# A change to a kernel

A Trainium2 kernel in raw Bass. Each change is traced through the code before it is run; then its result is given, and at the end why.

## The inputs

From the reference program:

~~~python
D_MODEL = 1024
BATCH = 1
SEQ = 256
DEPTH = 2
CHUNK = 64
N_MIXERS = 2
D_FF = 256 * ((8 * D_MODEL // 3 + 255) // 256)
RMS_EPS = 1e-6
L2_EPS = 1e-6
SC_WIDTH = 3
GDN_HEAD_DIM = 128
GDN_K_HEADS = D_MODEL // 128
GDN_V_HEADS = 2 * GDN_K_HEADS
GDN_KEY_DIM = GDN_K_HEADS * GDN_HEAD_DIM
GDN_VAL_DIM = GDN_V_HEADS * GDN_HEAD_DIM
GDN_CONV_WIDTH = 4
GDN_CONV_DIM = 2 * GDN_KEY_DIM + GDN_VAL_DIM
GDN_IN_DIM = GDN_CONV_DIM + GDN_VAL_DIM + 2 * GDN_V_HEADS
N_SC_LAYERS = (DEPTH + 1) // 2
N_GDN_LAYERS = DEPTH // 2
N_NORMS = 6
DEPTH_2 = 1
NSA_HEADS = 8
NSA_KV_HEADS = 2
NSA_HEAD_DIM = 64
NSA_GROUP = NSA_HEADS // NSA_KV_HEADS
NSA_WIDTH = NSA_HEADS * NSA_HEAD_DIM
CMP_BLOCK = 32
CMP_STRIDE = 16
SLC_BLOCK = 64
SLC_TOPK = 16
WINDOW = 512
Q_BLOCK = 128
FORCE_SCORE = 1e4
NEG_INF = -1e30
RWKV_HEADS = 8
RWKV_HEAD_DIM = 64
RWKV_WIDTH = RWKV_HEADS * RWKV_HEAD_DIM
DECAY_RANK = 64
ICLR_RANK = 64
VRES_RANK = 32
GATE_RANK = 128
LNX_EPS = 1e-5 * RWKV_HEAD_DIM
EPS = 1e-6
def setup_inputs(seed=0):
    out = dict(first_inputs(seed))
    for name, value in second_inputs(seed + 1).items():
        if name != "x":
            out[name + "_2"] = value
    return out
def setup_inputs(seed=0):
    import zlib
    import numpy as np
    out = dict(_drawn_inputs(seed))
    spreads = {}
    factors = {'gdn_dt_bias': 53.976,
     'gdn_norm_w': 4.634,
     'qk_gain_2': 8.0,
     'cmp_pe_2': 7.28,
     'rwkv_w_up_2': 4.495,
     'rwkv_k_k_2': 34.162,
     'rwkv_k_a_2': 3.441,
     'rwkv_ln_w_2': 3.864,
     'rwkv_ln_b_2': 23.71,
     'gdn_a_log': 8.0}
    for name, (base, spread) in spreads.items():
        noise = np.random.default_rng([zlib.crc32(name.encode()), seed]).standard_normal(out[name].shape)
        drawn = base * np.exp(spread * noise) if base else spread * noise
        out[name] = __import__('jax').numpy.asarray(drawn.astype(out[name].dtype))
    for name, factor in factors.items():
        out[name] = (out[name] * factor).astype(out[name].dtype)
    return out
~~~

## The kernel

This version passes the check below. Parts that the changes do not touch are left out, as marked.

~~~python
from contextlib import ExitStack
import numpy as np
import concourse.bass as bass
from concourse import mybir
F32 = mybir.dt.float32
F32R = mybir.dt.float32r
ALU = mybir.AluOpType
ACT = mybir.ActivationFunctionType
AX = mybir.AxisListType
P = 128
SEQ = 256
TB = SEQ // P
# ... lines 13 to 20 left out
ROWS = 2
RAWS, HIGHS = 10, 6
AHEAD = HIGHS - 1
GW = 512
def column_rows(ins):
    def rows(ap):
# ... lines 27 to 43 left out
def weight_groups(ins):
    g = []
    def halves(name, w, off, step, n, piece, k):
# ... lines 47 to 49 left out
        at = off
# ... lines 51 to 74 left out
    for name, at, n in (("low", 1536, 256), ("k", 512, 512), ("r", 0, 512), ("v", 1024, 512)):
# ... lines 76 to 85 left out
MIX_ORDER = {
# ... lines 87 to 117 left out
    "dve": [
# ... lines 119 to 126 left out
        ("nm", 2, 1, 0), ("nm", 2, 1, 1), ("inv", 2), ("coef", 2), ("P", 2, 0, 0), ("P", 2, 0, 1),
        ("P", 2, 1, 0), ("P", 2), "lw", ("cs", 0), ("cs", 1), ("sm", 3, 0), ("sm", 3, 1), ("nm", 3, 0, 0),
        ("nm", 3, 0, 1), ("nm", 3, 1, 0), ("nm", 3, 1, 1), ("cs", 2), ("cs", 3), "csp", ("inv", 3),
        ("coef", 3), ("P", 3, 0, 0), ("P", 3, 0, 1), ("P", 3, 1, 0), ("P", 3), ("shifted", 4), ("sm", 4, 0),
        ("sm", 4, 1), ("nm", 4, 0, 0), ("nm", 4, 0, 1), ("nm", 4, 1, 0), ("nm", 4, 1, 1), ("shifted", 6),
        ("inv", 4), ("coef", 4), ("P", 4, 0, 0), ("P", 4, 0, 1), ("P", 4, 1, 0), ("P", 4), ("shifted", 0),
        ("sm", 5, 0), ("sm", 5, 1), ("nm", 5, 0, 0), ("nm", 5, 0, 1), ("nm", 5, 1, 0), ("nm", 5, 1, 1),
        ("shifted", 2), ("inv", 5), ("coef", 5), ("P", 5, 0, 0), ("P", 5, 0, 1), ("P", 5, 1, 0), ("P", 5),
        "kmx", "rt", ("sm", 6, 0), ("sm", 6, 1), ("nm", 6, 0, 0), ("nm", 6, 0, 1), ("nm", 6, 1, 0),
        ("nm", 6, 1, 1), ("shifted", 8), "krnx", ("inv", 6), ("coef", 6), ("P", 6, 0, 0), ("P", 6, 0, 1),
        ("P", 6, 1, 0), ("P", 6), ("kkn", 0), ("sm", 7, 0), ("sm", 7, 1), ("nm", 7, 0, 0), ("nm", 7, 0, 1),
        ("nm", 7, 1, 0), ("nm", 7, 1, 1), ("kkn", 1), "bb", ("inv", 7), ("coef", 7), ("P", 7, 0, 0),
        ("P", 7, 0, 1), ("P", 7, 1, 0), ("P", 7), ("shifted", 10), ("ka1", 0), ("ka1", 1), ("ka1", 2),
        ("ka1", 3), "al", "kp", "be", ("rk", 0), ("rk", 1), ("rk", 2), ("rk", 3), "ka", "cwl", ("bonus", 0),
        ("bonus", 1), ("A", 1, 0), ("A", 1, 1), ("G1", 0, 0), ("G1", 0, 1), ("G1", 1, 0), ("G1", 1, 1),
# ... lines 142 to 155 left out
def build(nc, ins, out, stages):
    groups = weight_groups(ins)
    groups = [g for g in groups if g[0].rsplit("_", 1)[0] in stages or g[0] in stages]
    tiles = []
    tiles_of = [[] for _ in groups]
    def add_tiles(gi, k0, k1):
        rows = groups[gi][4] if groups[gi][3] < GW // 4 and len(groups[gi][2]) == 1 else ROWS
        for k in range(k0, k1, rows):
            tiles_of[gi].append(len(tiles))
            tiles.append((gi, k, min(rows, k1 - k)))
# ... lines 166 to 184 left out
    with ctx:
        def sb(name, shape, dt=F32):
            return ctx.enter_context(nc.sbuf_tensor(name, shape, dt))
        def at(name, shape, off, dt=F32):
# ... lines 189 to 206 left out
        ident = sb("ident", [P, P])
# ... lines 208 to 238 left out
        acc0, acc1, tr, aux = ([p[:, i, :] for i in range(2)] for p in pairs)
# ... lines 240 to 286 left out
        class Carve:
            def __init__(self, start, size):
                self.at, self.end = start, start + size
# ... lines 290 to 298 left out
        sums = [c(f"sums{i}", [4, SEQ]) for i in range(2)]
        rb = c("rb", [SEQ])
        place, earlier, count = [], [], [0] * 6
# ... lines 302 to 345 left out
        def load(sp, t):
# ... lines 347 to 357 left out
            rows = w.rearrange("(k p) c -> p k c", p=P)[:, k0:k0 + kn, :]
            for h in range(2):
                if len(cols) == 2:
                    sp.dma_start(dst[:, :, h * piece:(h + 1) * piece], rows[:, :, cols[h]:cols[h] + piece]).then_inc(landed[t % RAWS], 16)
                else:
                    ks = slice(h * kn // 2, (h + 1) * kn // 2)
                    sp.dma_start(dst[:, ks, :], rows[:, ks, cols[0]:cols[0] + n]).then_inc(landed[t % RAWS], 16)
# ... lines 365 to 388 left out
        def tile_products(pe, t, tb, xa, xb, before=None):
# ... lines 390 to 411 left out
        def products(pe, gi, xa, xb, before=None, at_=None, then=None, at2=None, then2=None):
# ... lines 413 to 419 left out
        def turned_products(pe, gi, two, then={}, second_pair=None):
            k = groups[gi][4]
            for i, t in enumerate(tiles_of[gi]):
# ... lines 423 to 426 left out
                for c in range(4):
# ... lines 428 to 430 left out
                    for kk in range(kn):
                        cols = slice(kk * GW + c * P, kk * GW + (c + 1) * P)
                        nc.tensor.matmul(o, high[t % HIGHS][:, cols], xhl[:, k0 + kk, :, :].rearrange("p two t -> p (two t)"), start=(k0 + kk == 0), stop=False)
                    for kk in range(kn):
                        cols = slice(kk * GW + c * P, kk * GW + (c + 1) * P)
# ... lines 436 to 454 left out
        def last_products(pe, gi, s, xa, xb, before=None, then={}, skip=0):
# ... lines 456 to 472 left out
        def keep_clock(pe, count, bank=aux[1]):
            for _ in range(count):
                nc.tensor.matmul(bank[:, 0:P], ident[:, :], ones[:, :], start=True, stop=True)
        def turn_x(pe, s, tb, h):
# ... lines 477 to 482 left out
            for i in range(4):
                mm = nc.tensor.transpose(tr[u % 2][:, i * P:(i + 1) * P], res[:, tb, (4 * h + i) * P:(4 * h + i + 1) * P], ident[:, :])
# ... lines 485 to 633 left out
        def transpose_prod(pe, gi, u):
# ... lines 635 to 637 left out
            for c in range(2):
                for tb in range(TB):
                    mm = nc.tensor.transpose(tr[u % 2][:, c * SEQ + tb * P:c * SEQ + (tb + 1) * P],
                                             prod[gi % 2][tb][:, c * P:(c + 1) * P], ident[:, :])
# ... lines 642 to 651 left out
        def hidden_low(dve, g, u, hhc):
            dve.wait_ge(hh_ready, hhc + g + 1)
            fh, fl = (x[:, :, :].rearrange("p c t -> p (c t)") for x in (hh, hl))
            s = slice(g * 512, (g + 1) * 512)
            nc.vector.tensor_tensor(fl[:, s], tr[u % 2][:, :], fh[:, s].bitcast(F32), ALU.subtract).then_inc(tr_free[u % 2], 1)
        FG = FC // 2
        class Ffn:
            factor, half_first = 0.5, False
            def __init__(self, name, g0, vector):
                self.name, self.g0, self.gain = name, g0, vector
                self.up, self.out = first[name + "_up"], first[name + "_down"]
                self.head = self.up
                self.n, self.norm, self.sil, self.hhc = plan["pre"], plan["post"], plan["sil"], plan["hhc"]
                self.norm_unit = plan["unit"]
                self.unit = plan["unit"] + DC // 2
                self.unscaled = plan["ffn"]
                plan["ffn"] += 1
                plan["pre"] += 1
                plan["post"] += 1
                plan["unit"] += DC // 2 + (2 if self.n else 4)
                plan["sil"] += 2
                plan["hhc"] += 1
# ... lines 674 to 679 left out
            def factors_pe(self, pe):
# ... lines 681 to 683 left out
                for tb in range(TB):
                    mm = nc.tensor.transpose(tr[u % 2][:, tb * P:(tb + 1) * P], prs[:, tb:tb + 1].broadcast_to([P, P]), ident[:, :])
# ... lines 686 to 805 left out
        class ShortConv:
            factor, half_first, unscaled = 1.0, True, None
            def __init__(self):
                self.cv, self.b, self.out = first["sc_cv"], first["sc_b"], first["sc_out"]
                self.head = self.cv
                self.n, self.norm = plan["pre"], plan["post"]
                self.norm_unit = plan["unit"]
                self.unit = plan["unit"] + DC // 2
                plan["pre"] += 1
                plan["post"] += 1
                self.sil = plan["sil"]
                plan["sil"] += 8
                plan["unit"] += DC // 2 + 4 + 4
                self.g0 = lambda c: vcol("norm_g", 2 * DC + c)
            def sp(self, sp):
                gain_sp(sp, self.norm, ins["norm_g"][0, 3, :])
            def turn_y(self, pe, v):
# ... lines 823 to 827 left out
                for c in range(2):
                    for tb in range(TB):
                        mm = nc.tensor.transpose(
                            tr[u % 2][:, c * SEQ + tb * P:c * SEQ + (tb + 1) * P],
                            prod[(self.b + g) % 2][tb][:, (2 * h + c) * P:(2 * h + c + 1) * P], ident[:, :])
# ... lines 833 to 921 left out
                self.y_dve(dve, 0)
                self.y_dve(dve, 1)
                stream_dve(dve, self.b + 1)
                low_to(dve, tiles_of[self.out][1] + AHEAD)
                self.y_dve(dve, 2)
                self.y_dve(dve, 3)
                between_dve(dve, self, nxt)
            def pool(self, pool, nxt):
                for u in range(4):
                    pool.wait_ge(sc_hh, u + 1)
                    nc.gpsimd.tensor_tensor(hl[:, 2 * u:2 * u + 2, :].rearrange("p c t -> p (c t)"), y_fm[u % 2],
                                            hh[:, 2 * u:2 * u + 2, :].rearrange("p c t -> p (c t)").bitcast(F32),
                                            ALU.subtract).then_inc(sc_hl, 1)
                between_pool(pool, self, nxt)
        def g1(i, n):
            return lambda c: vcol("norm_g", (6 * i + n) * DC + c)
        class Inverse:
            def __init__(self, tag, parts, levels, A, U, T, X, bt, bx):
                self.parts, self.levels, self.A, self.U, self.T, self.X, self.bt, self.bx = parts, levels, A, U, T, X, bt, bx
                self.identity = sem(tag + "_identity")
                self.x_psum = sem(tag + "_x_psum")
                self.x_ready = sem(tag + "_x_ready")
                self.u_psum = sem(tag + "_u_psum")
                self.t_psum = sem(tag + "_t_psum")
                self.u_ready = sem(tag + "_u_ready")
                self.t_ready = sem(tag + "_t_ready")
            def nth(self, r, l, h, levels):
                return len(self.parts) * (r * levels + l) + h + 1
            def all_done(self, r):
                return 2 * len(self.parts) * self.levels * (r + 1)
            def second(self, m, l):
                return m.rearrange("p j (k two b) -> p j k two b", two=2, b=1 << l)[:, :, :, 1, :]
            def tiles(self, h):
                for i, j in enumerate(self.parts[h]):
                    for f in range(2):
                        yield i, j, f, slice(64 * f, 64 * f + 64), slice(64 * (i % 2), 64 * (i % 2) + 64)
            def pool(self, pool, r):
                U = self.U(r)
                nc.gpsimd.tensor_copy(U[:, :, :], eye[:, :].unsqueeze(1).broadcast_to([P, U.shape[1], 64])).then_inc(self.identity, 1)
            def turned_bank(self, h, i):
                return self.bt[h][i // 8], i % 8 * 64
            def start_pe(self, pe, r, h):
                A = self.A(r)
                for i, j, f, rows, _ in self.tiles(h):
                    bank, o = self.turned_bank(h, i)
                    mm = nc.tensor.matmul(bank[rows, o:o + 64], A[rows, j, rows], ident[rows, rows], start=True, stop=True)
                mm.then_inc(self.x_psum, 1)
            def turn_pe(self, U, h):
# ... lines 970 to 976 stand in the diff
                pe.wait_ge(self.u_ready, 2 * self.nth(r, l - 1, h, self.levels))
                self.turn_pe(U, h).then_inc(self.t_psum, 1)
                for i, j, f, rows, turned in self.tiles(h):
                    mm = nc.tensor.matmul(self.bx[h][f][turned, i // 2 * 32:(i // 2 + 1) * 32], A[rows, j, rows], self.second(U[:, :, :], l)[rows, j], start=True, stop=True)
                mm.then_inc(self.x_psum, 1)
            def u_pe(self, pe, r, l, h):
                pe.wait_ge(self.x_ready, 2 * self.nth(r, l, h, self.levels))
                pe.wait_ge(self.t_ready, self.nth(r, l - 1, h, self.levels - 1))
                for i, j, f, rows, turned in self.tiles(h):
                    mm = nc.tensor.matmul(self.bx[h][i % 2][rows, 256 + i // 2 * 32:256 + (i // 2 + 1) * 32], self.T[turned, j // 2, f, :],
                                          self.X[turned, f, j // 2, :], start=True, stop=True)
                mm.then_inc(self.u_psum, 1)
            def t_act(self, act, r, l, h):
                p = self.parts[h]
                act.wait_ge(self.t_psum, self.nth(r, l - 1, h, self.levels - 1))
                for i in range(0, len(p), 8):
                    n = min(8, len(p) - i)
                    x = nc.scalar.activation(self.T[:, p[i] // 2:(p[i] + n) // 2].rearrange("p j f c -> p (j f c)"), self.bt[h][i // 8][:, 0:n * 64], ACT.Copy)
                x.then_inc(self.t_ready, 1)
            def x_dve(self, dve, r, l, h):
                p = self.parts[h]
                n = len(p) // 2
                mask = lvmask[:, l, :].unsqueeze(1).broadcast_to([P, n, 32])
                dve.wait_ge(self.x_psum, self.nth(r, l, h, self.levels))
                for f in range(2):
                    nc.vector.tensor_tensor(self.X[:, f, p[0] // 2:p[0] // 2 + n, :], self.bx[h][f][:, 0:n * 32].rearrange("p (j c) -> p j c", j=n), mask,
                                            ALU.mult).then_inc(self.x_ready, 1)
            def u_dve(self, dve, r, l, h):
                p, b = self.parts[h], 1 << l
                n = len(p) // 2
                dve.wait_ge(self.u_psum, self.nth(r, l - 1, h, self.levels - 1))
                for q in range(2):
                    u = self.second(self.U(r)[:, p[0] + q:p[-1] + 1:2, :], l)
                    d = self.bx[h][q][:, 256:256 + n * 32].rearrange("p (j k b) -> p j k b", j=n, b=b)
                    nc.vector.tensor_tensor(u, u, d, ALU.subtract).then_inc(self.u_ready, 1)
            def start_dve(self, dve, r, h):
                p = self.parts[h]
                n = len(p) // 2
                dve.wait_ge(self.x_psum, self.nth(r, 0, h, self.levels))
                for q in range(2):
                    for i in range(0, len(p), 8):
                        m = min(8, len(p) - i) // 2
                        x = nc.vector.tensor_tensor(self.X[:, q, p[i] // 2:p[i] // 2 + m, :],
                                                    self.bt[h][i // 8][:, 0:m * 128].rearrange("p (j q c) -> p j q c", q=2, c=64)[:, :, q, 1:64:2],
# ... lines 1021 to 1023 left out
                dve.wait_ge(self.x_ready, 2 * self.nth(r, 0, h, self.levels))
                for q in range(2):
                    u = self.U(r)[:, p[0] + q:p[-1] + 1:2, 1:64:2]
                    nc.vector.tensor_tensor(u, u, self.X[:, q, p[0] // 2:p[0] // 2 + n, :], ALU.subtract).then_inc(self.u_ready, 1)
        class GatedDelta:
# ... lines 1029 to 1041 left out
            def __init__(self):
# ... lines 1043 to 1075 left out
                self.A = [c(f"gdn_A{i}", [8, P]) for i in range(2)]
                self.T, self.X, self.X6 = c("gdn_T", [4, 2, 64]), c("gdn_X", [2, 4, 32]), c("gdn_X6", [4, 64])
# ... lines 1078 to 1089 left out
                self.U = c("gdn_U", [8, P])
# ... lines 1091 to 1155 left out
                self.inv = Inverse("gdn_inv", (range(8),), 6, lambda r: self.A[r % 2], lambda r: self.Uc[r % 2], self.T, self.X,
# ... lines 1157 to 1188 left out
            def turn_gates_pe(self, pe):
# ... lines 1190 to 1193 left out
                for tb in range(TB):
                    mm = nc.tensor.transpose(aux[1][:, 64 + tb * n:64 + (tb + 1) * n], self.sq[0][0:n, tb * P:(tb + 1) * P],
                                             ident[0:n, 0:n])
# ... lines 1197 to 1241 left out
            def pairs_pe(self, pe, s):
                if s < 8:
# ... lines 1244 to 1248 left out
                    for c in range(2):
                        for tb in range(TB):
                            mm = nc.tensor.transpose(tr[u % 2][:, c * SEQ + tb * P:c * SEQ + (tb + 1) * P],
                                                     prod[s // 2 % 2][tb][:, (2 * (s % 2) + c) * P:(2 * (s % 2) + c + 1) * P], ident[:, :])
                    mm.then_inc(tr_ready, 1)
                if s >= 2:
# ... lines 1255 to 1262 left out
                    for tb in range(TB):
                        for c in range(2):
                            mm = nc.tensor.transpose(self.back_bank(p)[:, tb * 256 + c * P:tb * 256 + (c + 1) * P],
                                                     self.channels(p)[:, c, tb * P:(tb + 1) * P], ident[:, :])
# ... lines 1267 to 1277 left out
            def back_act(self, act, p):
                bank = self.back_bank(p)
# ... lines 1280 to 1282 left out
                nc.scalar.activation(self.sq[p % 2][:, :], bank[:, :], ACT.Square).then_inc(self.g_sq_ready, 1)
                if p >= 4:
                    nc.scalar.activation(self.kt[:, :, 2 * (p - 4):2 * (p - 4) + 2, :], bank[:, :].rearrange("p (t c d) -> p t c d", t=TB, c=2),
# ... lines 1286 to 1301 left out
            def norms_dve(self, dve, p):
                dst, B = (self.s_qs, p) if p < 4 else (self.s_ks, p - 4)
                heads, vheads = slice(2 * B, 2 * B + 2), slice(4 * B, 4 * B + 4)
                dve.wait_ge(self.g_sq_ready, p + 1)
                nc.vector.tensor_reduce(dst[:, :, heads], self.sq[p % 2][:, :].rearrange("p (t c d) -> p t c d", t=TB, c=2), AX.X,
# ... lines 1307 to 1330 left out
            def value_in_pe(self, pe, s):
# ... lines 1332 to 1340 left out
                for c in range(2):
                    for tb in range(TB):
                        mm = nc.tensor.transpose(banks[2][:, c * SEQ + tb * P:c * SEQ + (tb + 1) * P],
                                                 prod[s // 2 % 2][tb][:, (2 * (s % 2) + c) * P:(2 * (s % 2) + c + 1) * P], ident[:, :])
# ... lines 1345 to 1365 left out
            def value_back_pe(self, pe, s):
                pe.wait_ge(self.g_silu, s + 1)
                for tb in range(TB):
                    for c in range(2):
                        mm = nc.tensor.transpose(banks[2][:, tb * 256 + c * P:tb * 256 + (c + 1) * P],
                                                 self.cv[s % 2][:, c * SEQ + tb * P:c * SEQ + (tb + 1) * P], ident[:, :])
# ... lines 1372 to 1543 left out
            def pool(self, pool, nxt):
                self.spread_pool(pool, 0)
                self.inv.pool(pool, 0)
                self.mask_pool(pool, 0)
                self.key_root_pool(pool)
                for R in range(self.NB + 1):
                    if R + 1 < self.NB:
# ... lines 1551 to 1554 left out
                        self.inv.pool(pool, R + 1)
# ... lines 1556 to 1610 left out
            def inverse_pe(self, pe, B, i):
                if i == 0:
# ... lines 1613 to 1617 left out
                    self.inv.start_pe(pe, B, 0)
                elif i < 11:
                    (self.inv.x_pe if i % 2 else self.inv.u_pe)(pe, B, (i + 1) // 2, 0)
# ... lines 1621 to 1624 left out
            def inverse_act(self, act, B, i):
                if i < 11 and i % 2:
                    self.inv.t_act(act, B, (i + 1) // 2, 0)
# ... lines 1628 to 1630 left out
            def inverse_dve(self, dve, B, i):
                if i == 0:
                    self.inv.start_dve(dve, B, 0)
                elif i < 11:
                    (self.inv.x_dve if i % 2 else self.inv.u_dve)(dve, B, (i + 1) // 2, 0)
# ... lines 1636 to 1766 left out
            def decay_act(self, act, B):
                act.wait_ge(self.g_D_psum, 2 * B + 1)
                for a in range(2):
                    nc.scalar.activation(self.A[B % 2][:, 4 * a:4 * a + 4, :].rearrange("p j s -> p (j s)"), tr[a][:, :], ACT.Exp).then_inc(self.g_D_ready, 1)
            def decay_turned_pe(self, pe, B):
                pe.wait_ge(self.g_D_ready, 2 * B + 2)
                for a in range(2):
                    for j in range(4):
                        mm = nc.tensor.transpose(tr[a][:, j * P:(j + 1) * P], self.A[B % 2][:, 4 * a + j, :], ident[:, :])
# ... lines 1776 to 1785 left out
            def grams_pe(self, pe, B):
                pe.wait_ge(self.g_DT_ready, 2 * B + 2)
                pe.wait_ge(self.g_silu, 5 + B)
                for a in range(2):
                    for tb in range(TB):
                        kf = self.kf[:, 2 * B + a, tb * P:(tb + 1) * P]
                        qf = self.qf[:, 2 * B + a, tb * P:(tb + 1) * P]
                        c = slice((2 * a + tb) * P, (2 * a + tb + 1) * P)
# ... lines 1794 to 1796 left out
            def grams_dve(self, dve, B):
# ... lines 1798 to 1800 left out
                for j in range(8):
                    a, v, tb = j // 4, j // 2 % 2, j % 2
                    A = self.A[B % 2][:, j, :]
                    nc.vector.scalar_tensor_tensor(
                        A, tr[0][:, (2 * a + tb) * P:(2 * a + tb + 1) * P], self.s_br2[:, tb, 4 * B + 2 * a + v:4 * B + 2 * a + v + 1],
                        A, ALU.mult, ALU.mult).then_inc(self.g_A_ready, 1)
# ... lines 1807 to 1813 left out
            def last_x_pe(self, pe, B):
                lo, hi = slice(0, 64), slice(64, 128)
                A, Uc = self.A[B % 2], self.Uc[B % 2]
                pe.wait_ge(self.inv.u_ready, self.inv.all_done(B))
                self.inv.turn_pe(Uc, 0).then_inc(self.g_last_t, 1)
                for j in range(8):
                    turned = slice(64 * (j % 2), 64 * (j % 2) + 64)
                    mm = nc.tensor.matmul(aux[1][turned, j // 2 * 64:(j // 2 + 1) * 64], A[hi, j, lo], Uc[hi, j, :], start=True, stop=True)
                mm.then_inc(self.g_last_x, 1)
            def last_u_pe(self, pe, B):
                pe.wait_ge(self.g_last_t_ready, B + 1)
                pe.wait_ge(self.g_last_x_ready, B + 1)
                for j in range(8):
                    turned = slice(64 * (j % 2), 64 * (j % 2) + 64)
                    mm = nc.tensor.matmul((aux[1], banks[3])[j % 2][0:64, 256 + j // 2 * 64:256 + (j // 2 + 1) * 64], self.T[turned, j // 2, 0, :],
                                          self.X6[turned, j // 2, :], start=True, stop=True)
                mm.then_inc(self.g_last_u, 1)
            def last_act(self, act, B):
                act.wait_ge(self.g_last_t, B + 1)
                nc.scalar.activation(self.T[:, :].rearrange("p j f c -> p (j f c)"), aux[0][:, :], ACT.Copy).then_inc(self.g_last_t_ready, 1)
# ... lines 1834 to 1836 left out
            def last_u_dve(self, dve, B):
                dve.wait_ge(self.g_last_u, B + 1)
                dve.wait_ge(self.g_U_diag, 2 * B + 2)
                for q in range(2):
                    nc.vector.tensor_scalar(self.U[0:64, q:8:2, 64:128], (aux[1], banks[3])[q][0:64, 256:512].rearrange("p (j c) -> p j c", c=64),
                                            -1.0, None, ALU.mult).then_inc(self.g_U_corner, 1)
            def last_diag_act(self, act, B):
                if B:
                    act.wait_ge(self.g_v1_psum, B)
                act.wait_ge(self.inv.u_ready, self.inv.all_done(B))
                for f in range(2):
                    nc.scalar.activation(self.U[:, :, 64 * f:64 * f + 64], self.Uc[B % 2][:, :, :], ACT.Copy,
                                         scale=lohi[:, f:f + 1]).then_inc(self.g_U_diag, 1)
            def values0_pe(self, pe, B):
# ... lines 1851 to 1859 left out
                for v in range(4):
                    mm = nc.tensor.matmul(tr[0][:, v * P:(v + 1) * P], self.U[:, 2 * v, :], self.vb[:, 0, 4 * B + v, :], start=True, stop=True)
# ... lines 1862 to 1904 left out
            def values1_pe(self, pe, B):
                pe.wait_ge(self.g_r_ready, 4 * B + 4)
                for v in range(4):
                    mm = nc.tensor.matmul(tr[0][:, v * P:(v + 1) * P], self.U[:, 2 * v + 1, :], self.vt[:, v, :], start=True, stop=True)
# ... lines 1909 to 1935 left out
            def mean_dve(self, dve, B):
                heads = slice(4 * B, 4 * B + 4)
                for tb in range(TB):
                    dve.wait_ge(self.g_osq_ready, 2 * B + tb + 1)
                    dve.wait_ge(self.g_qe_ready, 1)
                    nc.vector.tensor_reduce(self.oss[:, tb, heads], self.vn[:, tb], AX.X, ALU.add).then_inc(self.g_ored, 1)
# ... lines 1942 to 1944 left out
            def root_pool(self, pool, B):
                heads = slice(4 * B, 4 * B + 4)
# ... lines 1947 to 1961 left out
            def turn_pe(self, pe, B, h):
# ... lines 1963 to 1966 left out
                for c in range(2):
                    for tb in range(TB):
                        mm = nc.tensor.transpose(tr[u % 2][:, c * SEQ + tb * P:c * SEQ + (tb + 1) * P],
                                                 self.vb[:, tb, 4 * B + 2 * h + c, :], ident[:, :])
# ... lines 1971 to 1983 left out
        class Steps:
            def __init__(self, name, order):
                self.sem, self.order, self.n = sem(name), order, 0
                self.at = {x: i + 1 for i, x in enumerate(order)}
# ... lines 1988 to 1993 left out
        class Mixer:
# ... lines 1995 to 1997 left out
            def __init__(self):
# ... lines 1999 to 2037 left out
                self.bt, self.kt, self.vt = (c(f"rw_{x}t", [TB, 512]) for x in "bkv")
# ... lines 2039 to 2059 left out
                self.nm, self.sm, self.inv_, self.coef = (c("mix_" + x, [2, 4]) for x in ("nm", "sum", "inv", "coef"))
# ... lines 2061 to 2066 left out
                self.A = slab_("rw_A", [16, P], 0)
                self.RB = slab_("rw_RB", [16, P], 8)
                self.G1 = slab_("rw_G1", [16, P], 16)
                self.RK = at("rw_RK", [P, 16, P], arena_at)
                self.X = at("rw_X", [P, 2, 8, 32], arena_at + 12 * K)
                self.U = at("rw_U", [P, 16, ND], gate_at)
                self.T = slab_("rw_T", [8, 2, ND], 40)
                self.gv = slab_("rw_gv", [TB, NH, ND], 16)
                self.N1 = slab_("rw_N1", [NH, ND], 40)
                self.SA = slab_("rw_SA", [NH, ND], 42)
                self.RM = at("rw_RM", [P, NH, ND], gain_at)
                self.M = at("rw_M", [P, 4, ND], gain_at + 2 * K)
                self.y = slab_("rw_y", [TB, NH, ND], 0)
                self.ysq = slab_("rw_ysq", [TB, NH, ND], 36)
                self.yf = slab_("rw_yf", [4, SEQ], 28)
                self.onh = slab_("mix_onh", [4, SEQ], 20, F32R)
                self.onl = slab_("mix_onl", [4, SEQ], 24, F32R)
                self.orh = slab_("mix_orh", [4, SEQ], 4, F32R)
                self.orl = slab_("mix_orl", [4, SEQ], 32, F32R)
                self.yh = slab_("mix_yh", [8, SEQ], 8, F32R)
                self.yl = slab_("mix_yl", [8, SEQ], 16, F32R)
                self.inv = Inverse("rw_inv", (range(16),), 6, lambda r: self.A, lambda r: self.U, self.T, self.X, (aux,), (tr,))
            def sp(self, sp):
                pass
            def w1_sp(self, sp):
                if self.post:
                    sp.wait_ge(res_ready, 4 * (self.post - 1))
                for c in range(2):
                    for a in range(2):
                        sp.dma_start(self.w1[64 * a:64 * a + 64, c], ins["cmp_w1_2"][0, c].rearrange("(l two) d e -> two d l e", two=2)[a]).then_inc(self.w1_in, 16)
            def small_sp(self, sp):
                if self.post:
                    sp.wait_ge(res_ready, 4 * self.post)
                n = self.small_in
                sp.dma_start(self.w2[0:64], ins["cmp_w2_2"][0].rearrange("c e f -> e c f")).then_inc(n, 16)
                sp.dma_start(self.wua[0:64, :], ins["rwkv_w_up_2"][0]).then_inc(n, 16)
                sp.dma_start(self.wua[64:128, :], ins["rwkv_a_up_2"][0]).then_inc(n, 16)
                sp.dma_start(self.gup[:, :], ins["rwkv_g_up_2"][0]).then_inc(n, 16)
            def bank_done(self, pe, gi):
                for tb in range(TB):
                    wait_left(pe, gi, tb)
            def turn(self, pe, u, src):
                free_unit(pe, u)
                for c in range(2):
                    for tb in range(TB):
                        mm = nc.tensor.transpose(tr[u % 2][:, c * SEQ + tb * P:c * SEQ + (tb + 1) * P], src(c, tb), ident[:, :])
# ... lines 2113 to 2117 left out
            def turn_z(self, pe):
                self.bank_done(pe, self.kv)
                for c in range(2):
                    u = self.uc + c
                    free_unit(pe, u)
                    for g in range(2):
                        for tb in range(TB):
                            src = prod[self.kv % 2][tb][:, c * P + 64 * g:c * P + 64 * g + 64]
                            o = g * SEQ + tb * P
                            nc.tensor.matmul(tr[u % 2][0:64, o:o + P], src, ident[:, :], start=True, stop=True)
                            if tb == 0:
                                mm = nc.tensor.matmul(tr[u % 2][64:128, o:o + P - 1], src, ident[:, 1:P], start=True, stop=True)
                            else:
                                mm = nc.tensor.matmul(tr[u % 2][64:128, o - 1:o + P - 1], src, ident[:, :], start=True, stop=True)
# ... lines 2132 to 2316 left out
            def heads_norm(self, dve, name, sq, at_, n, f, eps):
                nc.vector.tensor_reduce(self.nst[:, :, at_:at_ + n], sq.rearrange("p t (h d) -> p t h d", d=ND),
                                                    AX.X, ALU.add).then_inc(self.DV.sem, self.DV.one(name + "red"))
# ... lines 2320 to 2322 left out
            def dve(self, dve, nxt):
# ... lines 2324 to 2336 left out
                for a in range(2):
                    r = slice(64 * a, 64 * a + 64)
# ... lines 2339 to 2393 left out
                def y_low(u):
                    v = self.uy + u
                    dve.wait_ge(AC.sem, AC.at["y_high", u])
                    s_ = slice(2 * u, 2 * u + 2)
# ... lines 2398 to 2449 left out
            def nsa_pe(self, pe):
# ... lines 2451 to 2478 left out
                for tb in range(TB):
                    for c in range(4):
                        o = (tb * 4 + c) * 16
                        for g in range(2):
                            r = slice(64 * g, 64 * g + 64)
# ... lines 2484 to 2487 left out
                for u in range(8):
# ... lines 2489 to 2499 left out
                    for g in range(2):
                        s_, bank = self.S[u % 2][g], (tr[0], aux[1])[g]
                        if u < 2:
                            nc.tensor.transpose(bank[:, 3 * P:4 * P], self.cs[:, u, 4 * g:4 * g + 4, :].rearrange("p h n -> p (h n)"), ident[:, :])
                        for k in range(3):
                            mm = nc.tensor.transpose(bank[:, k * P:(k + 1) * P], s_[:, k * P:(k + 1) * P], ident[:, :])
# ... lines 2506 to 2509 left out
            def values_pe(self, pe, c):
# ... lines 2511 to 2516 left out
                    pe.wait_ge(AC.sem, AC.at["on", 0])
                for tb in range(TB):
                    o = (c % 2) * SEQ + tb * P
                    n = 2 * tb + 3
                    for i in range(n):
                        for g in range(2):
                            r = slice(64 * g, 64 * g + 64)
# ... lines 2524 to 2530 left out
            def scores_pe(self, pe, u):
# ... lines 2532 to 2537 left out
                for tb in range(TB):
                    for g in range(2):
                        r = slice(64 * g, 64 * g + 64)
# ... lines 2541 to 2552 left out
            def nsa_act(self, act):
# ... lines 2554 to 2577 left out
                for u in range(8):
# ... lines 2579 to 2590 left out
                    for g in range(2):
                        bank = (tr[0], aux[1])[g]
                        if u < 2:
                            nc.scalar.activation(self.PTc[u][:, g * P:(g + 1) * P], bank[:, 3 * P:4 * P], ACT.Copy).then_inc(AC.sem, AC.one(("PTc", u, g)))
                        nc.scalar.activation(self.PT[u % 2][g][:, :], bank[:, 0:384], ACT.Copy).then_inc(AC.sem, AC.one(("PT", u) if g else ("PTb", u)))
# ... lines 2596 to 2602 left out
                nc.scalar.activation(self.on[:, 2 * m:2 * m + 2, :].rearrange("p c t -> p (c t)"), aux[0][:, :], ACT.Copy).then_inc(self.AC.sem, self.AC.one(("on", m)))
            def masked(self, dve, u):
# ... lines 2605 to 2611 left out
                for b in range(2):
                    s_ = self.S[u % 2][b]
                    dve.wait_ge(DV.sem, DV.at["sm", u, b])
                    for tb in range(TB):
                        i = 2 * b + tb
                        nc.vector.tensor_reduce(self.nm[:, u % 2, i:i + 1], s_[:, 0:P] if tb == 0 else s_[:, P:3 * P], AX.X, ALU.max,
                                                       negate=True).then_inc(DV.sem, DV.one(("nm", u, b, tb)))
            def nsa_dve(self, dve):
# ... lines 2620 to 2638 left out
                nc.vector.tensor_reduce(self.cm[:, :, :], cs, AX.X, ALU.max).then_inc(DV.sem, DV.one("cmax"))
# ... lines 2640 to 2643 left out
                nc.vector.tensor_reduce(self.csum[:, :, :], cs, AX.X, ALU.add).then_inc(DV.sem, DV.one("csum"))
# ... lines 2645 to 2668 left out
            def weights_dve(self, dve, u):
# ... lines 2670 to 2672 left out
                nc.vector.reciprocal(self.inv_[:, u % 2, :], self.sm[:, u % 2, :]).then_inc(DV.sem, DV.one(("inv", u)))
                dve.wait_ge(DV.sem, DV.at["inv", u])
# ... lines 2675 to 2690 left out
            def side_turn(self, pe, i, h):
                gi, ch = self.rw[i]
                self.bank_done(pe, gi)
                for c in range(2):
                    for tb in range(TB):
                        mm = nc.tensor.transpose(tr[1][:, c * SEQ + tb * P:c * SEQ + (tb + 1) * P],
                                                 prod[gi % 2][tb][:, (2 * h + c) * P:(2 * h + c + 1) * P], ident[:, :])
                mm.then_inc(self.PE.sem, self.PE.one(("turned", ch + 2 * h)))
            def side_pe(self, pe):
# ... lines 2700 to 2704 left out
                for i in range(2):
                    r = slice(64 * i, 64 * i + 64)
# ... lines 2707 to 2740 left out
                for h in range(2):
# ... lines 2742 to 2746 left out
                    for p in (2 * h, 2 * h + 1):
                        for tb in range(TB):
                            mm = nc.tensor.matmul(tr[1][:, (p % 2) * SEQ + tb * P:(p % 2) * SEQ + (tb + 1) * P],
                                                  self.tmp[2][:, :, :].rearrange("p a t -> p (a t)")[:, (tb * 4 + p) * P:(tb * 4 + p + 1) * P],
                                                  ident[:, :], start=True, stop=True)
# ... lines 2752 to 2872 left out
            def gram_pe(self, x, y, banks, Bt):
                for j in range(8 * Bt, 8 * Bt + 8):
                    p, hp, tb = self.unit(j)
                    r, t = slice(64 * hp, 64 * hp + 64), slice(tb * P, (tb + 1) * P)
# ... lines 2877 to 2881 left out
            def turn_three(self, pe, i, src, banks):
                for tb in range(TB):
                    for p in range(4):
                        mm = nc.tensor.transpose(banks[tb][:, p * P:(p + 1) * P], src[:, p, tb * P:(tb + 1) * P], ident[:, :])
                mm.then_inc(self.PE.sem, self.PE.one(("tm", i)))
            def rwkv_pe(self, pe):
# ... lines 2888 to 2903 left out
                pe.wait_ge(AC.sem, AC.at["on", 1])
# ... lines 2905 to 2917 left out
                self.gram_pe(self.al, self.be, acc[1], 0).then_inc(PE.sem, PE.one(("A", 0)))
                pe.wait_ge(AC.sem, AC.at["tm", 0, 1])
                pe.wait_ge(AC.sem, AC.at["tm", 2, 1])
                self.gram_pe(self.al, self.be, tr, 1).then_inc(PE.sem, PE.one(("A", 1)))
                yield
                for i in range(11):
                    if i == 0:
                        pe.wait_ge(AC.sem, AC.at["A", 0, 1])
                        pe.wait_ge(DV.sem, DV.at["A", 1, 1])
# ... lines 2927 to 2932 left out
                    elif i == 2:
                        pe.wait_ge(DV.sem, DV.at["G1", 1, 1])
                        for c in range(4):
                            tb, hf = c // 2, c % 2
                            rows = slice(64 * hf, 64 * hf + 64)
# ... lines 2938 to 2958 left out
                pe.wait_ge(self.inv.u_ready, self.inv.all_done(0))
                pe.wait_ge(DV.sem, DV.at["RB", 1, 1])
                for c in range(4):
                    tb, hf = c // 2, c % 2
                    rows = slice(64 * hf, 64 * hf + 64)
# ... lines 2964 to 3008 left out
            def rwkv_act(self, act):
# ... lines 3010 to 3020 left out
                act.wait_ge(PE.sem, PE.at["A", 0])
                for hp in range(2):
                    nc.scalar.activation(self.part(self.A, 0, hp), acc[1][hp][:, :].rearrange("p (q t s) -> p q t s", q=2, t=2),
                                         ACT.Copy).then_inc(AC.sem, AC.one(("A", 0, hp)))
# ... lines 3025 to 3041 left out
                for c in range(4):
                    hf = c % 2
                    rows = slice(64 * hf, 64 * hf + 64)
# ... lines 3045 to 3094 left out
            def rwkv_dve(self, dve):
# ... lines 3096 to 3106 left out
                dve.wait_ge(PE.sem, PE.at["A", 1])
                for hp in range(2):
                    nc.vector.tensor_copy(self.part(self.A, 1, hp), tr[hp][:, :].rearrange("p (q t s) -> p q t s", q=2, t=2)).then_inc(DV.sem, DV.one(("A", 1, hp)))
# ... lines 3110 to 3125 left out
                for c in range(4):
                    tb, hf = c // 2, c % 2
                    rows = slice(64 * hf, 64 * hf + 64)
                    if c:
                        dve.wait_ge(PE.sem, PE.at["aM", c])
                        for hp in range(2):
                            nc.vector.tensor_tensor(self.N1[rows, hp:8:2, :], tr[hp][rows, 0:4 * ND].rearrange("p (q d) -> p q d", q=4),
                                                    self.gv[rows, tb, hp:8:2, :], ALU.add).then_inc(DV.sem, DV.one(("N1", c) if hp else ("N1", c, 0)))
# ... lines 3134 to 3143 left out
                    nc.vector.tensor_scalar(self.SA[rows].rearrange("p h d -> p (h d)"), acc[1][0][rows, :], -1.0, None, ALU.mult).then_inc(DV.sem, DV.one(("SA", c)))
# ... lines 3145 to 3192 left out
            def mean_dve(self, dve, tb):
                DV, mean = self.DV, self.ln[:, tb, 0:8]
                dve.wait_ge(DV.sem, DV.at["yb", tb])
                nc.vector.tensor_reduce(mean, self.y[:, tb], AX.X, ALU.add).then_inc(DV.sem, DV.one(("ysum", tb)))
# ... lines 3197 to 3202 left out
            def var_dve(self, dve, tb):
                DV, var = self.DV, self.ln[:, tb, 8:16]
                dve.wait_ge(self.AC.sem, self.AC.at["ysq", tb])
                nc.vector.tensor_reduce(var, self.ysq[:, tb], AX.X, ALU.add).then_inc(DV.sem, DV.one(("ysqs", tb)))
# ... lines 3207 to 3234 left out
        class ConvFfn:
            norm, half_first = None, False
            def __init__(self):
                self.up, self.out = first["ffn2_up"], first["ffn2_down"]
                self.head = self.up
                self.n, self.post = plan["pre"], plan["post"]
                self.norm_unit = plan["unit"]
                self.unit = plan["unit"] + DC // 2
                plan["pre"] += 1
                plan["post"] += 1
                plan["unit"] += DC // 2 + 2 * FG
                self.g0 = lambda c: vcol("norm_ffn", c)
                self.tap2, self.tap1, self.half, self.silu_done, self.y_done, self.high_done, self.low_done = (
                    sem("ffn2_" + x) for x in ("tap2", "tap1", "half", "silu", "y", "high", "low"))
                c = Carve(arena_at, 10 * 4096)
                self.conv = [[c(f"ffn2_conv{i}{h}", [2, SEQ]) for h in range(2)] for i in range(2)]
                self.y = [c(f"ffn2_y{i}", [2 * SEQ]) for i in range(2)]
# ... lines 3252 to 3373 left out
        def rows_start(eng, b, sem_):
            r = 0
            for _, rows, n in vec_rows[b]:
                for c in range(P // rows.shape[1]):
                    eng.dma_start(stage_rows[b][r:r + n, c * rows.shape[1]:(c + 1) * rows.shape[1]], rows).then_inc(sem_, 16)
# ... lines 3379 to 3431 left out
        def _(pool):
            pool.memset(ident[:, :], 0.0).then_inc(ident_zero, 1)
# ... lines 3434 to 3444 left out
            pool.tensor_tensor(eye[:, :], ident[:, 0:64], ident[:, 64:128], ALU.add).then_inc(consts, 1)
# ... lines 3446 to 3530 left out
~~~

## The check

Each version is built for the chip and then run in the instruction-level simulator with its race detector on. The run must end, and the outputs must be finite and agree with the reference within bounds. A version can fail by a data race, a semaphore race, a deadlock, NaN or inf, wrong values, a read of memory that it has not written, or a refusal by the build. The simulator fills memory that was never written with NaN and refuses most reads of bytes that still belong to an earlier tile.

## Change 1, to the kernel above

~~~diff
--- before.py
+++ after.py
@@ -970,7 +970,10 @@
                 p = self.parts[h]
                 for i in range(0, len(p), 2):
                     bank, o = self.turned_bank(h, i)
-                    mm = nc.tensor.transpose(bank[:, o:o + 128], U[:, p[i]:p[i] + 2, :].rearrange("p j c -> p (j c)"), ident[:, :])
+                    for f in range(2):
+                        rows = slice(64 * f, 64 * f + 64)
+                        mm = nc.tensor.transpose(bank[:, o + 64 * f:o + 64 * f + 64], U[rows, p[i]:p[i] + 2, :].rearrange("p j c -> p (j c)"),
+                                                 ident[rows, rows])
                 return mm
             def x_pe(self, pe, r, l, h):
                 A, U = self.A(r), self.U(r)
~~~

### Trace

1. One hunk, in `Inverse.turn_pe`. One transpose per pair of units, reading `U[:, p[i]:p[i]+2, :]` against the full `ident` into `bank[:, o:o + 128]`, becomes two. Each reads 64 partitions `rows` of the same `U` pair against `ident[rows, rows]`, and writes all partitions of 64 columns at `o + 64 * f`. No semaphore, tile or buffer is added. Callers are `x_pe` and `last_x_pe`.

2. Shapes and legality. The input for f=0 is `U[0:64, p:p+2, :]`, which is K=64 by M=128. The identity is 64x64 and the output is [128, 64]. The contraction partitions of data and identity agree: 0..63 for f=0, 64..127 for f=1. `ident[64:128, 64:128]` is an identity block, already used by `start_pe`. Output starts at partition 0. Both tile starts are allowed ones, and each output stays inside one 2 KiB bank.

3. Are the values the same? The old result at partition 64*j+c, column o+q was `U[q, p+j, c]`. The new f=0 instruction gives q=0..63 at columns o..o+63, and f=1 gives q=64..127 at columns o+64..o+127. The layout is identical, so `t_act`, which copies `bt[h][i // 8][:, 0:n * 64]` into `T` as (j f c), reads what it read before.

4. Column ranges by hand, for the gated-delta instance with `range(8)`: i=0 has o=0 and writes 0:64 and 64:128; i=2 has o=128; i=6 has o=384 and writes 384:448 and 448:512. All are within 512 fp32. For the mixer with `range(16)`, i=0..6 go to `tr[0]`. At i=8, `turned_bank` gives `tr[1]`, o=0; at i=14, o=384. Each column is written once per call, so clearing of written-bits by a later transpose costs no data: nothing accumulates here.

5. Completion. `turn_pe` returns the last `mm`, which is i=6 (or 14) with f=1, and `.then_inc(self.t_psum, 1)` is attached to it. The Trainium skill's tensor engine page says matmuls complete in program order, so one increment on the last covers the earlier ones. The count per call stays 1, and `t_act` waits for the same `nth` value. The `u_ready` wait before the call still covers both halves of `U`. Semaphores are undisturbed.

6. Is there a new conflict between neighbouring instructions on TensorE? The old instruction used all 128 rows, so there was only one row tile. The new pair is:
 f=0: rows 0..63, row tile at 0, output partitions 0..127, bank `bt[h][0]`, columns 0:64.
 f=1: rows 64..127, row tile at 64, output partitions 0..127, the same bank, columns 64:128.
 The Trainium skill's PSUM page says that different row tiles cannot access the same PSUM bank at the same time, that software must synchronise them, and that two such writes of one tiling mode into one bank and quadrant raise a collision error even though the instructions are on one engine. Disjoint columns do not help, because the unit is bank x quadrant. Here all four quadrants are shared.

7. Does anything separate them in time? Between f=0 and f=1 no wait is issued, and the next pair (i=2, f=0) follows directly on the other row tile. The tensor engine page describes matmuls on different row groups running concurrently, starting about 4 ns apart. In-order completion keeps the end order but not exclusivity. For i=0..6 this makes seven back-to-back alternations in one bank.

8. Comparison with the other half-height products. `x_pe` reads `A[rows, ...]` and writes `self.bx[h][f]`, a separate bank for each row tile. `u_pe` reads `self.T[turned, ...]`, whose rows follow i % 2, and writes `self.bx[h][i % 2]`, again one bank per row tile. `last_u_pe` picks `(aux[1], banks[3])[j % 2]` the same way. `start_pe` shares a bank but writes `bank[rows, ...]`, so its two row tiles land in different quadrants. The new transposes have neither a separate bank nor separate quadrants.

9. Other places: in `x_pe`, the last turned transpose (row tile 64) is followed by products into `bx`, which for the mixer is `aux` against `tr`; no same-bank meeting there. `last_x_pe` writes `aux[1]`, while `last_act` reads the turned result from `aux[0]`; also apart.

10. Weighing: values, shapes, bounds and semaphore counts all hold. The fault is step 6: two unordered TensorE writes from row tiles 0 and 64 into one PSUM bank and the same quadrants. It is met at the first `turn_pe` call, in the first inversion's level 1, before any output exists. The forecast is a PSUM bank conflict reported as a race.

Verdict before the run: it fails with a data race (chance of passing: 8 in 100).

### Result

The version failed with a data race.

~~~text
PsumBankConflict: PSUM bank conflict (core 0): PE WRITE(aux) and the earlier PE WRITE(aux) both use PSUM bank 6, partitions 0-31, and nothing orders them: the earlier instruction is PE instruction #3810 and engine PE is only synchronized with PE instructions through #3799. PSUM collision: two Tensor Engine matmuls from different row tiles (stationary operands at SBUF partitions 0 and 64, tiling mode 64x128) write the same PSUM bank quadrant (partitions 0-127 and 0-127) without ordering. The PE array runs different row tiles of one tiling mode concurrently; on trn2 this is NRT error 1004 (PSUM_COLLISION) at 4 or more fp32 columns per matmul and silently wrong sums at 1-2 columns.
Prior Instruction I-12575 :  PE Matmult wait:S[gdn_inv_u_ready]>=2 out=[dt.float32@aux_set:[[1024, 128], [1, 64]]] in=[dt.float32@ident_set:[[128, 64], [1, 64]], dt.float32@gdn_Uc0_95_set:[[512, 64], [1, 128]]] start_tensor_calc=True stop_tensor_calc=True is_transpose=True tile_size=(64, 128) tile_position=(0, 0) 
Current Instruction I-12576 :  PE Matmult out=[dt.float32@aux_set+64:[[1024, 128], [1, 64]]] in=[dt.float32@ident_set+8256:[[128, 64], [1, 64]], dt.float32@gdn_Uc0_95_set+32768:[[512, 64], [1, 128]]] start_tensor_calc=True stop_tensor_calc=True is_transpose=True tile_size=(64, 128) tile_position=(64, 0) 
~~~

## Trying a fix

Steps 6 and 7 found it: I-12575 is i=0, f=0 at row tile 0; I-12576 is f=1 at row tile 64, both in bank 6. PE's ordering stops at #3799, before #3810. All f=0 writes must complete, confirmed by a semaphore wait, before f=1 begins.

~~~diff
--- before.py
+++ after.py
@@ -967,10 +967,13 @@
                     mm = nc.tensor.matmul(bank[rows, o:o + 64], A[rows, j, rows], ident[rows, rows], start=True, stop=True)
                 mm.then_inc(self.x_psum, 1)
-            def turn_pe(self, U, h):
+            def turn_pe(self, pe, U, h, n):
                 p = self.parts[h]
-                for i in range(0, len(p), 2):
-                    bank, o = self.turned_bank(h, i)
-                    for f in range(2):
-                        rows = slice(64 * f, 64 * f + 64)
+                for f in range(2):
+                    if f:
+                        mm.then_inc(self.t_psum, 1)
+                        pe.wait_ge(self.t_psum, n)
+                    rows = slice(64 * f, 64 * f + 64)
+                    for i in range(0, len(p), 2):
+                        bank, o = self.turned_bank(h, i)
                         mm = nc.tensor.transpose(bank[:, o + 64 * f:o + 64 * f + 64], U[rows, p[i]:p[i] + 2, :].rearrange("p j c -> p (j c)"),
                                                  ident[rows, rows])
@@ -979,5 +982,5 @@
                 A, U = self.A(r), self.U(r)
                 pe.wait_ge(self.u_ready, 2 * self.nth(r, l - 1, h, self.levels))
-                self.turn_pe(U, h).then_inc(self.t_psum, 1)
+                self.turn_pe(pe, U, h, 2 * self.nth(r, l - 1, h, self.levels - 1) + r - 1).then_inc(self.t_psum, 1)
                 for i, j, f, rows, turned in self.tiles(h):
                     mm = nc.tensor.matmul(self.bx[h][f][turned, i // 2 * 32:(i // 2 + 1) * 32], A[rows, j, rows], self.second(U[:, :, :], l)[rows, j], start=True, stop=True)
@@ -992,5 +995,5 @@
             def t_act(self, act, r, l, h):
                 p = self.parts[h]
-                act.wait_ge(self.t_psum, self.nth(r, l - 1, h, self.levels - 1))
+                act.wait_ge(self.t_psum, 2 * self.nth(r, l - 1, h, self.levels - 1) + r)
                 for i in range(0, len(p), 8):
                     n = min(8, len(p) - i)
@@ -1819,5 +1822,5 @@
                 A, Uc = self.A[B % 2], self.Uc[B % 2]
                 pe.wait_ge(self.inv.u_ready, self.inv.all_done(B))
-                self.inv.turn_pe(Uc, 0).then_inc(self.g_last_t, 1)
+                self.inv.turn_pe(pe, Uc, 0, 11 * (B + 1)).then_inc(self.g_last_t, 1)
                 for j in range(8):
                     turned = slice(64 * (j % 2), 64 * (j % 2) + 64)
~~~

PE waits until every row-tile-0 transpose has completed before row tile 64 enters the same banks. Each `x_pe` now adds two to `t_psum`; `last_x_pe` adds one, making 11 per gated-delta round. `t_act` and both PE waits use those totals, and `g_last_t` keeps its count. The risk is a left-out `t_psum` waiter or another same-bank neighbour. No semaphore is added, so a pass is likely. Chance of passing: 87 in 100.

The patched version passed the check.

The run confirms that the added wait cures the conflict and that the new `t_psum` totals fit; no chip run was made. "must complete" is too strong: writes into separate banks need no such order, and the mixer has two. There f=1 in `aux[0]` also waits for f=0 in `aux[1]`. Given up is overlap between the two halves; the split itself stays. No hunk was tested alone, and no other printed place needs mending.

## Why change 1 failed

The Trainium skill's PSUM page states the rule that decides: writes from different row tiles of one tiling mode into one PSUM bank and quadrant need an order that software supplies. Before the change, each transpose used all 128 rows, so the calls of `turn_pe` had no second row tile to meet.

A chip would be harmed too: the PSUM page records error 1004 for such writes at 4 or more fp32 columns, and these have 64. No chip run is shown.

The trace in hindsight. The forecast was right, and step 6 decided it; step 7 showed that no wait stood between the halves. The patched version adds that wait.

Step 4 is false in "For the mixer with `range(16)`, i=0..6 go to `tr[0]`" and "At i=8, `turned_bank` gives `tr[1]`". The mixer passes `(aux,), (tr,)` as `bt, bx`, so the banks are `aux[0]` and `aux[1]`. Step 9 is false in "`bx`, which for the mixer is `aux` against `tr`": there `bx` is `tr` and the turned result is in `aux`. The two are still apart, so the finding stands.

The gated-delta banks in the constructor call were left out. The message settles that its turned bank is in aux, and its wait of 2 confirms the first level-1 call of step 10.

To carry over. When TensorE writes come from different row tiles of one tiling mode, as after a full-height transpose or matmul is split by operand partitions, check that those with no wait or explicit drain between them do not share a PSUM bank and quadrant; disjoint columns and in-order completion do not separate them.
